# Transformer layer with two attention kinds and product-key expert routing

A Trainium2 kernel in Tile, and a series of changes to it. Each change is traced through the code, then its result is given.

The kernel takes 512 tokens of width 1024 as four blocks of 128: it projects them, runs eight softmax heads and eight heads of a second attention per block, projects out, normalizes, and routes each token to experts. Expert rows for blocks 0 and 1 are fetched by indirect DMA, and blocks 2 and 3 go through all experts densely with one-hot gates. The work is written as Python generators whose steps `run`, `mix` and `go` interleave; inside `tc.manual_schedule()` the order of the code is kept, and elsewhere ready work may be reordered. Many of the weights stream through the four slots of tag `w`, and PSUM is split into single banks such as `a`, `b`, `tr`, `m0` to `m2` and two of `h`. Semaphore waits come from the tracked reads and writes of each tile.

## The inputs

The reference program's inputs, by name, type and shape:

~~~text
x: float32 [1, 512, 1024]
w_in: float32 [1, 1024, 3072]
w_out: float32 [1, 1024, 1024]
ln1_g: float32 [1, 1024]
ln1_b: float32 [1, 1024]
peer_wq: float32 [1, 1024, 2048]
peer_sub_keys: float32 [1, 8, 2, 128, 128]
peer_u: float32 [1, 16384, 1024]
peer_v: float32 [1, 16384, 1024]
ln2_g: float32 [1, 1024]
ln2_b: float32 [1, 1024]
~~~

## The kernel

This version passes the check below. Parts that the changes do not touch are left out, as marked.

~~~python
from contextlib import ExitStack
from itertools import cycle
import numpy as np
import concourse.bass as bass
import concourse.tile as tile
from concourse import mybir
from concourse._compat import with_exitstack
F32 = mybir.dt.float32
F32R = mybir.dt.float32r
BF16 = mybir.dt.bfloat16
I32 = mybir.dt.int32
U32 = mybir.dt.uint32
AF = mybir.ActivationFunctionType
OP = mybir.AluOpType
AX = mybir.AxisListType
PSUM = bass.MemoryType.PSUM
P = 128
S = 512
D = 1024
KD = D // P
NT = S // P
HD = 64
NH = 8
PH = 8
TOPK = 16
NSEL = PH * TOPK
ALPHA = float(np.float32(2.0 ** 0.25))
EPS = 1e-5
NEG = -1.0e30
FMIN = -3.0e38
CUTS = [16, 8, 5, 4, 3, 2, 2, 2] + [1] * 8
OFFS = [sum(CUTS[:i]) for i in range(16)]
NCAND = sum(CUTS)
# ... lines 34 to 58 left out
PARTS = (0,), (1, 2, 3)
SPAN = slice(0, P), slice(P, S)
ND = S - 2 * P
GRP = 16
NG32 = ND // GRP
CG = 8
TG = 4
LEAD = 30
KT = 6
MIXB = (6, 4, 4)
PRE0 = 72
QGATH = 3
QH = 2
PRE1 = 7
GSTEP = 24
GBUF = 3
GB1, GB2, GB3 = 5, 4, 2
NG = 4 * P
GEND = P - 8
WBUF = 4
GST = 64
MAGIC = 12582912.0
PRE = 2 * P - 8
@with_exitstack
def build(ctx, nc, tc, a):
    def open_pool(stack, name, side, bufs=1, space=None):
        kw = {"space": space} if space is not None else {}
        return stack.enter_context(tc.tile_pool(name=name, bufs=bufs, side=side, **kw))
# ... lines 87 to 104 left out
    def high(pool, src, shape, nm, bufs=2):
        hi = pool.tile(shape, F32R, name=nm + "h", bufs=bufs)
        lo = pool.tile(shape, F32R, name=nm + "l", bufs=bufs)
        nc.scalar.activation(hi, src, AF.Copy)
        return hi, lo
    def low(src, parts):
        nc.vector.tensor_sub(parts[1], src, parts[0].bitcast(F32))
    def mm3(ps, ah, al, bh, bl, first, last, **kw):
        nc.tensor.matmul(ps, ah, bh, start=first, stop=False, **kw)
        nc.tensor.matmul(ps, ah, bl, start=False, stop=False, **kw)
        nc.tensor.matmul(ps, al, bh, start=False, stop=last, **kw)
    def wload(src, shape):
        w = wst.tile(shape, F32, name="w", bufs=WBUF)
        nc.sync.dma_start(w, src)
        parts = high(wsp, w, shape, "w")
        low(w, parts)
        return parts
    mm_banks = cycle(("m0", "m1", "m2"))
    def bank(nm):
        if nm == "mm":
            nm = next(mm_banks)
        return (ps_h if nm == "h" else ps_f).tile([P, 512], F32, name=nm, bufs=2 if nm == "h" else 1)
    def half_stats(r, st, i):
        nc.vector.bn_stats(st[:, i], r[:, i * 512:(i + 1) * 512])
    def stats_tile():
        return keep.tile([P, 2, 6], F32, name="st", bufs=4)
    def stats(st):
        s_ = stats_steps(st)
        next(s_)
        return next(s_)
    def stats_steps(st):
        mv = keep.tile([P, 2], F32, name="mv", bufs=2)
        nc.vector.bn_aggr(mv, st.rearrange("p a b -> p (a b)"))
        w = keep.tile([P, 4], F32, name="lw", bufs=2)
        nc.vector.tensor_scalar_add(w[:, 0:1], mv[:, 1:2], EPS)
        nc.scalar.activation(w[:, 1:2], w[:, 0:1], AF.Ln)
        nc.scalar.activation(w[:, 2:3], w[:, 1:2], AF.Exp, scale=-0.5)
        yield mv
        nc.vector.tensor_mul(w[:, 3:4], w[:, 2:3], w[:, 2:3])
# ... lines 144 to 146 left out
        yield mv, w[:, 2:3]
    def transpose4(src, nm="tr"):
        tr = bank(nm).rearrange("p (j t) -> p j t", j=4)
        for j in range(4):
            nc.tensor.transpose(tr[:, j], src[:, j * P:(j + 1) * P], ident)
        return tr
    nc.scalar.preload_act_table_set("natural_log_exp_and_others")
    ones = const.tile([P, 1], F32, name="ones")
    nc.vector.memset(ones, 1.0)
    x2 = keep.tile([P, NT, D], F32, name="x2")
    gate0 = keep.tile([P, NSEL], F32, name="gate0")
    eidx = [[keep.tile([P, NSEL // 2], I32, name=f"eidx{t}{e}") for e in range(2)] for t in range(2)]
    hg = keep.tile([P, NSEL], F32, name="hg")
    gate1 = keep.tile([P, NSEL], F32, name="gate1")
    hg1 = keep.tile([P, NSEL], F32, name="hg1")
    gd = tc.dram_tile([P, P // CG - 1, NG32 - 1, CG, GRP], F32, name="gd")
    xh = xsp.tile([P, KD, S - P], F32R, name="x2h")
    xl = xsp.tile([P, KD, S - P], F32R, name="x2l")
    x0f = xsp.tile([P, KD, P], F32, name="x0f")
    o0f = xsp.tile([P, KD, P], F32, name="o0f")
    kA = qkv.tile([P, 4, S], F32, name="kA")
    kB = qkv.tile([P, 4, S], F32, name="kB")
    qA, qB = {}, {}
    v = qkv.tile([P, NT, D], F32, name="v")
    ident = const.tile([P, P], F32, name="c_ident")
    cs = qw.tile([P, NT, 32], F32, name="c_cs")
    small = const.tile([P, 48 + P], F32, name="c_small")
    iota = small[:, 48:]
    smallb = const.tile([P, 48], BF16, name="smallb")
    def xs(tb, k):
        sl = slice((tb - 1) * P, tb * P)
        return xh[:, k, sl], xl[:, k, sl]
    def split_x(k, t):
        nc.scalar.activation(xh[:, k], t, AF.Copy)
        nc.vector.tensor_sub(xl[:, k], t, xh[:, k].bitcast(F32))
    def rotary(q, tb):
        c_ = cs[:, tb, None, :]
        t1 = qw.tile([P, NH, 16], F32, name="t1")
        t2 = qw.tile([P, NH, 16], F32, name="t2")
        nc.vector.tensor_mul(t1, q[:, :, 0:16], c_[:, :, 0:16].to_broadcast([P, NH, 16]))
        nc.vector.tensor_mul(t2[:, :, 0:8], q[:, :, 8:16], c_[:, :, 16:24].to_broadcast([P, NH, 8]))
        nc.vector.tensor_mul(t2[:, :, 8:16], q[:, :, 0:8], c_[:, :, 24:32].to_broadcast([P, NH, 8]))
        nc.vector.tensor_add(q[:, :, 0:16], t1, t2)
    def turn(q, dst):
        tr = bank("tr").rearrange("p (j t) -> p j t", j=4)
        for j in range(4):
            nc.tensor.transpose(tr[:, j], q[:, 2 * j:2 * j + 2].rearrange("p h d -> p (h d)"), ident)
        nc.scalar.activation(dst, tr, AF.Copy)
    GROUPS = ("rot", kA, 1.0), ("tok", 0, 1.0), ("rot", qA, -0.125), ("t", kB, 1.0), ("t", qB, 0.125), ("tok", 512, 1.0)
    def target(g, pair):
        dst = GROUPS[g][1]
        if isinstance(dst, dict):
            dst[pair] = qkv.tile([P, 4, len(PARTS[pair]) * P], F32, name=f"q{'AB'[dst is qB]}{pair}")
            return dst[pair]
        return dst if isinstance(dst, int) else dst[:, :, SPAN[pair]]
    def scaled(tb, kind, scale, ps):
        q = qw.tile([P, NH, HD], F32, name="q", bufs=2)
        nc.scalar.activation(q.rearrange("p h d -> p (h d)"), ps, AF.Copy, scale=scale)
        if kind == "rot":
            rotary(q, tb)
        return q
    def place_tok(tb, kind, dst, scale, ps):
        if kind == "tok":
            nc.scalar.activation(v[:, tb, dst:dst + 512], ps, AF.Copy)
            return
        turn(scaled(tb, kind, scale, ps), dst)
    def project_block0():
        late = {}
        n = 0
        for g, (kind, _, scale) in enumerate(GROUPS):
            dst = target(g, 0)
            ps = bank("mm")
            wd, kn = (256, 4) if kind == "t" else (512, 2)
            for i in range(4):
                ch, kq = (i // 2, i % 2) if kind == "t" else (0, i)
                w = wst.tile([P, kn, wd], F32, name="w", bufs=WBUF)
                src = a["w_in"][g, i].rearrange("p (k c) -> p k c", k=kn)
                if g == i == 0:
                    for k in range(2):
                        (nc.scalar, nc.sync)[k].dma_start(w[:, k], src[:, k])
                        (nc.sync, nc.scalar)[k].dma_start(x0f[:, 2 * k:2 * k + 2], a["x0T"][:, 2 * k:2 * k + 2])
                    nc.sync.dma_start(x0f[:, 4:], a["x0T"][:, 4:])
                else:
                    nc.sync.dma_start(w, src)
                for k in range(kn):
                    kk = kn * kq + k
                    nc.tensor.matmul(ps[:, ch * wd:(ch + 1) * wd], x0f[:, kk], w[:, k], start=kk == 0, stop=kk == KD - 1)
                n += 1
                if n in late:
                    turn(*late.pop(n))
                yield
            if g == 0:
                for t, n_ in ((ident, "c_ident"), (cs, "c_cs"), (small, "c_small")):
                    nc.gpsimd.dma_start(t, a[n_])
            if kind == "tok":
                place_tok(0, kind, dst, scale, ps)
            else:
                late[n + (2 if kind == "rot" else 1)] = scaled(0, kind, scale, ps), dst
    def project_in():
        tbs = PARTS[1]
        n = len(tbs)
        for g, (kind, _, scale) in enumerate(GROUPS):
            dst = target(g, 1)
            pst = None if kind == "t" else [bank("mm") for _ in range(n)]
            wd, kn = (256, 4) if kind == "t" else (512, 2)
            for i in range(4):
                ch, kq = (i // 2, i % 2) if kind == "t" else (0, i)
                if g == 0:
                    for k in range(2):
                        t = qw.tile([P, 3 * P], F32, name="xt", bufs=2)
                        nc.sync.dma_start(t, a["xT"][:, 2 * kq + k, P:])
                        split_x(2 * kq + k, t)
                wh, wl = wload(a["w_in"][g, i].rearrange("p (k c) -> p k c", k=kn), [P, kn, wd])
                if g == i == 0:
                    yield
                if kind == "t" and kq == 0:
                    pst = [bank("mm") for _ in range(2)]
                for k in range(kn):
                    kk = kn * kq + k
                    if kind == "t":
                        for j in range(2):
                            sl = slice(j * P, (j + 1) * P)
                            mm3(pst[j][:, :n * P], wh[:, k, sl], wl[:, k, sl], xh[:, kk], xl[:, kk], kk == 0, kk == KD - 1)
                    else:
                        for t in range(n):
                            mm3(pst[t], *xs(tbs[t], kk), wh[:, k], wl[:, k], kk == 0, kk == KD - 1)
                    if k < kn - 1:
                        yield
                if kind == "t" and kq == 1:
                    for j in range(2):
                        nc.scalar.activation(dst[:, 2 * ch + j], pst[j][:, :n * P], AF.Copy, scale=scale)
                yield
            if kind != "t":
                for t in range(n):
                    place_tok(tbs[t], kind, dst if kind == "tok" else dst[:, :, t * P:(t + 1) * P], scale, pst[t])
    def group(tb):
        st = {"po": bank("h")}
        for n_ in ("nm", "z", "rz"):
            st[n_] = work.tile([P, NH], F32, name=n_, bufs=3)
        return st
    def head_a(tb, h, st, tag):
        n = (tb + 1) * P
        rows = slice((h % 2) * 64, (h % 2) * 64 + 64)
        ps = bank(tag)
        nc.tensor.matmul(ps[:, :n], qA[tb > 0][rows, h // 2, max(tb - 1, 0) * P:max(tb, 1) * P], kA[rows, h // 2, :n], start=True, stop=True)
        yield
        s_ = work.tile([P, 512], F32, name="su", bufs=5)
        nc.vector.tensor_tensor_reduce(s_[:, :n], ps[:, :n], maska[:, (3 - tb) * P:], 1.0, 3.0e38,
                                       op0=OP.add, op1=OP.min, accum_out=st["nm"][:, h:h + 1])
        yield
        nc.scalar.activation(s_[:, :n], s_[:, :n], AF.Exp, bias=st["nm"][:, h:h + 1], scale=-1.0, accum_out=st["z"][:, h:h + 1])
        yield
        tr = ps.rearrange("p (b t) -> p b t", b=4)
        for kb in range(tb + 1):
            nc.tensor.transpose(tr[:, kb], s_[:, kb * P:(kb + 1) * P], ident)
        yield
        pT = s_.rearrange("p (b t) -> p b t", b=4)
        nc.scalar.activation(pT[:, :tb + 1], tr[:, :tb + 1], AF.Copy)
        yield
        for kb in range(tb + 1):
            nc.tensor.matmul(st["po"][:, h * HD:(h + 1) * HD], pT[:, kb], v[:, kb, h * HD:(h + 1) * HD], start=kb == 0, stop=kb == tb)
        yield
    def head_b(tb, h, st, tag):
        n = (tb + 1) * P
        rows = slice((h % 2) * 64, (h % 2) * 64 + 64)
        ps = bank(tag).rearrange("p (b t) -> p b t", b=4)
        for kb in range(tb + 1):
            nc.tensor.matmul(ps[:, kb], kB[rows, h // 2, kb * P:(kb + 1) * P], qB[tb > 0][rows, h // 2, max(tb - 1, 0) * P:max(tb, 1) * P],
                             start=kb == 0, stop=False, skip_group_check=True)
        nc.tensor.matmul(ps[:, tb], identb, maskb, start=False, stop=True, skip_group_check=True)
        yield
        zf = ps.rearrange("p b t -> p (b t)")[:, :n]
        u = work.tile([P, 512], F32, name="su", bufs=5)
        nc.scalar.activation(u[:, :n], zf, AF.Abs)
        nc.scalar.activation(u[:, :n], u[:, :n], AF.Exp, scale=-1.0)
        nc.scalar.activation(u[:, :n], u[:, :n], AF.Ln, bias=ones)
        yield
        nc.vector.scalar_tensor_tensor(u[:, :n], zf, 0.0, u[:, :n], op0=OP.max, op1=OP.add)
        yield
        nc.tensor.matmul(zf, tri, u[:, :n], start=False, stop=tb == 0, skip_group_check=True)
        for j in range(1, tb + 1):
            nc.tensor.matmul(zf[:, :n - j * P], mones, u[:, j * P:n], start=False, stop=j == tb, skip_group_check=True)
        yield
        nc.scalar.activation(u[:, :n], zf, AF.Exp)
        yield
        at = u.rearrange("p (b t) -> p b t", b=4)
        for kb in range(tb + 1):
            nc.tensor.matmul(st["po"][:, h * HD:(h + 1) * HD], at[:, kb], v[:, kb, 512 + h * HD:512 + (h + 1) * HD], start=kb == 0, stop=kb == tb)
        yield
    def close_a(st):
        o = work.tile([P, 512], F32, name="o", bufs=3)
        nc.vector.reciprocal(st["rz"], st["z"])
        nc.vector.tensor_mul(o.rearrange("p (h d) -> p h d", h=NH), st["po"].rearrange("p (h d) -> p h d", h=NH), st["rz"][:, :, None].to_broadcast([P, NH, HD]))
        return o
    def close_b(st):
        o = work.tile([P, 512], F32, name="o", bufs=3)
        nc.scalar.activation(o, st["po"], AF.Copy)
        return o
    def heads(tb, done, one, close, k0):
        st = group(tb)
        for h in range(NH):
            for _ in one(tb, h, st, next(tags)):
                pass
            yield
        done.append((close(st), tb, k0))
    def heads_a(tb, done):
        return heads(tb, done, head_a, close_a, 0)
    def heads_b(tb, done):
        return heads(tb, done, head_b, close_b, 4)
    def xcol(tb, ks):
        return x1[:, ks] if tb == 1 else xf[:, ks, (tb - 2) * P:(tb - 1) * P]
    def place(done):
        for o, tb, k0 in done:
            tr = transpose4(o)
            if tb:
                nc.scalar.activation(xcol(tb, slice(k0, k0 + 4)), tr, AF.Copy)
                continue
            nc.scalar.activation(o0f[:, k0:k0 + 4], tr, AF.Copy)
        done.clear()
    def epilogue(kind, tb, st):
        o = (close_a if kind == "a" else close_b)(st)
        yield
        place([(o, tb, 0 if kind == "a" else 4)])
        yield
    def four_a(g, st, tag):
        ps = bank(tag).rearrange("p (i t) -> p i t", i=4)
        hs = slice(g, NH, 2)
        rows = slice(g * 64, g * 64 + 64)
        for i in range(4):
            nc.tensor.matmul(ps[:, i], qA[0][rows, i], kA[rows, i, :P], start=True, stop=True)
        yield
        u, w = (work.tile([P, 512], F32, name="su", bufs=5).rearrange("p (i t) -> p i t", i=4) for _ in range(2))
        nc.vector.tensor_add(u, ps, maska[:, None, 3 * P:].to_broadcast([P, 4, P]))
        nc.vector.tensor_reduce(st["nm"][:, hs], u, axis=AX.X, op=OP.min)
        nc.vector.tensor_sub(u, u, st["nm"][:, hs, None].to_broadcast([P, 4, P]))
        nc.scalar.activation(u, u, AF.Exp, scale=-1.0)
        nc.vector.reduce_sum(st["z"][:, hs], u, axis=AX.X)
        yield
        for i in range(4):
            nc.tensor.transpose(ps[:, i], u[:, i], ident)
        yield
        nc.scalar.activation(w, ps, AF.Copy)
        yield
        for i in range(4):
            h = 2 * i + g
            nc.tensor.matmul(st["po"][:, h * HD:(h + 1) * HD], w[:, i], v[:, 0, h * HD:(h + 1) * HD], start=True, stop=True)
        yield
    def four_b(g, st, tag):
        zf = bank(tag)
        ps = zf.rearrange("p (i t) -> p i t", i=4)
        rows = slice(g * 64, g * 64 + 64)
        for i in range(4):
            nc.tensor.matmul(ps[:, i], kB[rows, i, :P], qB[0][rows, i], start=i == 0, stop=False, skip_group_check=True)
        for i in range(4):
            nc.tensor.matmul(ps[:, i], identb, maskb, start=False, stop=False, skip_group_check=True)
        yield
        u = work.tile([P, 512], F32, name="su", bufs=5)
        nc.scalar.activation(u, zf, AF.Abs)
        nc.scalar.activation(u, u, AF.Exp, scale=-1.0)
        nc.scalar.activation(u, u, AF.Ln, bias=ones)
        nc.vector.scalar_tensor_tensor(u, zf, 0.0, u, op0=OP.max, op1=OP.add)
        yield
        nc.tensor.matmul(zf, tri, u, start=False, stop=True, skip_group_check=True)
        nc.scalar.activation(u, zf, AF.Exp)
        yield
        for i in range(4):
            h = 2 * i + g
            nc.tensor.matmul(st["po"][:, h * HD:(h + 1) * HD], u[:, i * P:(i + 1) * P], v[:, 0, 512 + h * HD:512 + (h + 1) * HD], start=True, stop=True)
        yield
    def x0(ks):
        return x0f[:, ks]
    def until(main, side, ratio):
        n = 0
        for _ in main:
            n += 1
            while n >= ratio:
                n -= ratio
                next(side, None)
    def chain(*steps):
        for s_ in steps:
            yield from s_
    def run(*steps):
        ratio = steps[-1] if isinstance(steps[-1], tuple) else (1,) * len(steps)
        for _ in mix(*steps[:len(ratio)], ratio):
            pass
    def mix(*steps):
        ratio = steps[-1]
        live = [(s_, r) for s_, r in zip(steps, ratio)]
        while live:
            for s_, r in list(live):
                for _ in range(r):
                    if next(s_, s_) is s_:
                        live.remove((s_, r))
                        break
                    yield
    def head(steps, n):
        for _ in range(n):
            if next(steps, steps) is steps:
                return
            yield
    sts = {}
    top, topi = {}, {}
    def add_out(tb, c, ps):
        sl = slice(c * 512, (c + 1) * 512)
        nc.vector.scalar_tensor_tensor(x2[:, tb, sl], x2[:, tb, sl], ALPHA, ps, op0=OP.mult, op1=OP.add)
        if c == 0:
            sts[tb] = stats_tile()
        half_stats(x2[:, tb], sts[tb], c)
    def wraw(src, shape):
        w = wst.tile(shape, F32, name="w", bufs=WBUF)
        nc.sync.dma_start(w, src)
        return w
    def first_out(kq):
        for c in range(2):
            if c not in psf:
                psf[c] = bank(("h", "mm")[c])
            w = wraw(a["w_out"][c, kq], [P, 2, 512])
            for k in range(2):
                kk = 2 * kq + k
                nc.tensor.matmul(psf[c], o0f[:, kk], w[:, k], start=kk == 0, stop=kk == KD - 1)
            if kq == 3:
                add_out(0, c, psf[c])
            yield
    psf = {}
    wo, ln1 = {}, []
    def load_out():
        for c in range(2):
            for kq in range(4):
                wo[c, kq] = wop.tile([P, 2, 512], F32, name=f"wo{c}{kq}")
                nc.scalar.dma_start(wo[c, kq], a["w_out"][c, kq])
                yield
        for n in ("ln1_g", "ln1_b"):
            ln1.append(wop.tile([P, D], F32, name=n))
            nc.scalar.dma_start(ln1[-1], a[n].to_broadcast([P, D]))
            yield
    def project_out(tb):
        for c in range(2):
            ps = bank(("m2", "tr")[c])
            for kq in range(4):
                for k in range(2):
                    kk = 2 * kq + k
                    nc.tensor.matmul(ps, xcol(tb, kk), wo[c, kq][:, k], start=kk == 0, stop=kk == KD - 1)
                yield
            if c == 0:
                yield
            add_out(tb, c, ps)
    def normalize(tb):
        t = [] if tb == 0 else ln1
        if tb == 0:
            for n in ("ln1_g", "ln1_b"):
                t.append(wst.tile([P, D], F32, name="w", bufs=WBUF))
                nc.sync.dma_start(t[-1], a[n].to_broadcast([P, D]))
        r = x2[:, tb]
        s_ = stats_steps(sts[tb])
        mv = next(s_)
        halves = [slice(g * 512, (g + 1) * 512) for g in range(2)]
        for sl in halves:
            nc.vector.scalar_tensor_tensor(r[:, sl], r[:, sl], mv[:, 0:1], t[0][:, sl], op0=OP.subtract, op1=OP.mult)
        if tb:
            yield
        mv, rs = next(s_)
        for sl in halves:
            nc.vector.scalar_tensor_tensor(r[:, sl], r[:, sl], rs, t[1][:, sl], op0=OP.mult, op1=OP.add)
        yield
        for g in range(2):
            tr = transpose4(r[:, g * 512:(g + 1) * 512], "a" if g and tb == 0 else "tr")
            ks = slice(4 * g, 4 * g + 4)
            if tb:
                nc.scalar.activation(xcol(tb, ks), tr, AF.Copy)
            else:
                nc.scalar.activation(x0(ks), tr, AF.Copy)
        yield
    def topk16(tb, i, sc):
        for _ in topk_ops(tb, i, sc):
            pass
    def topk_ops(tb, i, sc):
        s2 = rq.tile([P, P], F32, name="s2", bufs=3)
        nc.vector.max(top[tb][:, i, 0:8], sc)
        yield
        nc.vector.max_index(topi[tb][:, i, 0:8], top[tb][:, i, 0:8], sc)
        yield
        nc.vector.match_replace(s2, top[tb][:, i, 0:8], sc, FMIN)
        yield
        nc.vector.max(top[tb][:, i, 8:16], s2)
        yield
        nc.vector.max_index(topi[tb][:, i, 8:16], top[tb][:, i, 8:16], s2)
        yield
    def keys(c):
        skT = rq.tile([P, 2, P], F32, name="skT", bufs=2)
        nc.sync.dma_start(skT, a["skT"][:, 2 * c:2 * c + 2])
        return skT
    def tops(tbs):
        for tb in tbs:
            p = r1 if tb == 1 else rp
            top[tb] = p.tile([P, 16, 16], F32, name=f"top{tb}")
            topi[tb] = p.tile([P, 16, 16], U32, name=f"topi{tb}")
    def query_first():
        tops((0,))
        ws = [wraw(a["peer_wq"][:, 0, kh], [P, 4, 256]) for kh in range(2)]
        for c in range(8):
            skT = keys(c)
            sc = rq.tile([P, 3, P], F32, name="sc", bufs=2)
            for j in range(2):
                sl = slice(j * P, (j + 1) * P)
                ps = bank("h")[:, :P]
                for kk in range(KD):
                    nc.tensor.matmul(ps, ws[kk // 4][:, kk % 4, sl], x0(kk), start=kk == 0, stop=kk == KD - 1)
                qT = rq.tile([P, 3 * P], F32, name="qT", bufs=2)[:, :P]
                nc.scalar.activation(qT, ps, AF.Copy)
                psc = bank("ab"[j])[:, :P]
                nc.tensor.matmul(psc, qT, skT[:, j], start=True, stop=True)
                nc.scalar.activation(sc[:, j], psc, AF.Copy)
            if c < 7:
                ws = [wraw(a["peer_wq"][:, c + 1, kh], [P, 4, 256]) for kh in range(2)]
            for j in range(2):
                topk16(0, 2 * c + j, sc[:, j])
            yield
    wqt, skt, qps, qts, scs = {}, {}, {}, {}, {}
    def load_q(c):
        if c < 8:
            for kh in range(2):
                wqt[c, kh] = wq.tile([P, 4, 256], F32, name="wq", bufs=4)
                nc.sync.dma_start(wqt[c, kh], a["peer_wq"][:, c, kh])
            skt[c] = keys(c)
    def q_mm(it, tbs):
        c, j = it // 2, it % 2
        fresh = it not in qps
        if fresh:
            qps[it] = bank("ab"[j])[:, :3 * P]
        for kk in range(KD):
            w = wqt[c, kk // 4][:, kk % 4, j * P:(j + 1) * P]
            rows = [(slice(P, 3 * P), xf[:, kk])] if 2 in tbs else []
            if 1 in tbs:
                rows.append((slice(0, P), x1[:, kk]))
            for n, (sl, x_) in enumerate(rows):
                nc.tensor.matmul(qps[it][:, sl], w, x_, start=fresh and kk == n == 0, stop=kk == KD - 1, skip_group_check=True)
    def q_copy(it):
        qts[it] = rq.tile([P, 3 * P], F32, name="qT", bufs=2)
        nc.scalar.activation(qts[it], qps.pop(it), AF.Copy)
    def q_scores(it):
        qT, skT = qts.pop(it), skt[it // 2]
        psc = bank(("m0", "m1")[it % 2])[:, :3 * P]
        for t in range(3):
            sl = slice(t * P, (t + 1) * P)
            nc.tensor.matmul(psc[:, sl], qT[:, sl], skT[:, it % 2], start=True, stop=True)
        scs[it] = rq.tile([P, 3, P], F32, name="sc", bufs=3)
        nc.scalar.activation(scs[it].rearrange("p t n -> p (t n)"), psc, AF.Copy)
    def route_steps(tb, h0=0, n=PH):
        hs = slice(h0, h0 + n)
        ks = slice(h0 * 16, (h0 + n) * 16)
        NK = n * 16
        def rt(shape, nm, dt=F32):
            return rq.tile(shape, dt, name=nm, bufs=1)
# ... lines 600 to 612 left out
        def best_ops(h):
            c2 = rq.tile([P, NCAND], F32, name="c2", bufs=2)
# ... lines 615 to 646 left out
        HS = H2 * 16
        big = [P, H2, 16, 16]
        for e in range(n // H2):
            sl = slice(e * HS, (e + 1) * HS)
            geb = rt([P, HS, 16], "eq", BF16)
            nc.vector.tensor_tensor(geb, posb[:, sl, None].to_broadcast([P, HS, 16]), smallb[:, None, 0:16].to_broadcast([P, HS, 16]), op=OP.is_ge)
            yield
            ge = (rq if tb else wst).tile([P, HS, 16], F32, name="w", bufs=1 if tb else WBUF)
# ... lines 655 to 668 left out
        for e in range(n // H2):
            sl = slice(e * HS, (e + 1) * HS)
            eq = rt([P, HS, 16], "eq", BF16)
            nc.vector.tensor_tensor(eq, bob[:, sl, None].to_broadcast([P, HS, 16]), smallb[:, None, 32:48].to_broadcast([P, HS, 16]), op=OP.is_equal)
# ... lines 673 to 680 left out
        if tb < 2:
            for e in range(h0 // H2, (h0 + n) // H2):
                sl = slice(e * HS - h0 * 16, (e + 1) * HS - h0 * 16)
                nc.vector.scalar_tensor_tensor(eidx[tb][e], i1[:, sl], float(P), i2[:, sl], op0=OP.mult, op1=OP.add)
            return
        tr = bank("tr").rearrange("p (j t) -> p j t", j=4)
        for j, s_ in enumerate((i1, i2, gt_.rearrange("p h k -> p (h k)"))):
            nc.tensor.transpose(tr[:, j], s_, ident)
        s1 = rp.tile([P, P], BF16, name="s1", bufs=2)
        sg = rp.tile([P, 2, P], F32, name="sg", bufs=2)
        nc.scalar.activation(s1, tr[:, 0], AF.Copy)
        nc.scalar.activation(sg, tr[:, 1:3], AF.Copy)
        gate[tb] = s1, sg
        yield
    def load_x2():
        for tb in range(NT):
            nc.sync.dma_start(x2[:, tb], a["x"][tb * P:(tb + 1) * P])
            yield
# ... lines 699 to 702 left out
    def gather(n):
        tb, kind, j = n // (2 * P), n // P % 2, n % P
        if n < PRE0:
            pool, nm, more = g3, "g3", GB3
        else:
            pool, nm, more = (g2[0], "g2", GB2) if g2 else (None, None, 0)
        if n % (GB1 + more) < GB1:
            pool, nm, more = gat, "g", GB1
        u = pool.tile([P, D], F32, name=nm, bufs=more)
        nc.gpsimd.indirect_dma_start(out=u, out_offset=None, in_=a["peer_v" if kind else "peer_u"],
                                     in_offset=bass.IndirectOffsetOnAxis(ap=eidx[tb][j // 64][:, j % 64:j % 64 + 1], axis=0))
        return u
    def gather_use(n, u):
        tb, kind, j = n // (2 * P), n // P % 2, n % P
        gate_, hs = sets[tb]
        x = x2[:, tb]
        if kind == 0:
            nc.vector.scalar_tensor_tensor(u, u, 1.0, x, op0=OP.mult, op1=OP.mult, accum_out=hs[:, j:j + 1])
            if j == P - 1:
                nc.scalar.activation(hs, hs, AF.Gelu)
                nc.vector.tensor_scalar_mul(x, x, ALPHA)
            return
        if j == 0:
            nc.vector.tensor_mul(hs, hs, gate_)
        if j == 1:
            nc.vector.tensor_scalar_mul(yg[0], u, hs[:, j:j + 1])
        else:
            acc = (x, yg[0])[j % 2]
            nc.vector.scalar_tensor_tensor(acc, u, hs[:, j:j + 1], acc, op0=OP.mult, op1=OP.add)
        if kind and j == P - 1:
            nc.vector.tensor_add(x, x, yg[0])
    done = issued = 0
    limit = 0
    def gathers(n):
        nonlocal done, issued
        while done < n:
            ahead_ = GB1 + (GB2 if g2 else GB3 if issued < PRE0 else 0)
            while issued < min(done + ahead_ - 1, limit):
                gus[issued] = gather(issued)
                issued += 1
            gather_use(done, gus.pop(done))
            done += 1
            yield
    pb = project_block0()
    with tc.manual_schedule():
        run(head(pb, 12))
    def wcl(name, shape):
        t = work.tile(shape, F32, name=name, bufs=1)
        nc.gpsimd.dma_start(t, a[name])
        return t
    maska = wcl("c_maska", [P, NT * P])
    tri = wcl("c_tri", [P, P])
    maskbf = work.tile([P, 512], F32, name="su", bufs=5)[:, :P]
    nc.gpsimd.dma_start(maskbf, a["c_maskb"])
    identb = work.tile([P, P], BF16, name="identb", bufs=1)
    nc.vector.tensor_copy(identb, ident)
    nc.vector.tensor_copy(smallb, small[:, :48])
    maskb = work.tile([P, P], BF16, name="maskb", bufs=1)
    nc.vector.tensor_copy(maskb, maskbf)
    mones = work.tile([P, P], F32, name="mones", bufs=1)
# ... lines 763 to 765 left out
    NS = len(steps)
    hot1, hot, hot2, gps, stages = {}, {}, {}, {}, {}
    def one_hot_b(s):
        if s < NS:
            tb, t = steps[s]
            hot1[s] = gb.tile([P, P, TG], BF16, name="o1b", bufs=GBUF)
            nc.vector.tensor_tensor(hot1[s], gate[tb][0][:, None, t:t + TG].to_broadcast([P, P, TG]), iob, op=OP.is_equal)
    def one_hot_2(s):
        if s < NS:
            tb, t = steps[s]
            hot2[s] = gb.tile([P, TG, P], F32, name="o2")
            nc.vector.tensor_tensor(hot2[s], gate[tb][1][:, 0, t:t + TG, None].to_broadcast([P, TG, P]),
                                    iota[:, None, :].to_broadcast([P, TG, P]), op=OP.is_equal)
    def gated(s):
        if s < NS:
            tb, t = steps[s]
            o1b = hot1.pop(s)
            hot[s] = gb.tile([P, TG, P], F32, name="o1", bufs=GBUF)
            for j in range(TG):
                nc.scalar.activation(hot[s][:, j], o1b[:, :, j], AF.Copy, scale=gate[tb][1][:, 1, t + j:t + j + 1])
    def g_mm(s):
        o1, o2 = hot.pop(s), hot2.pop(s)
        gps[s] = bank(("a", "b", "mm", "mm", "mm")[s % 5])
        for j in range(TG):
            nc.tensor.matmul(gps[s][:, j * P:(j + 1) * P], o2[:, j], o1[:, j], start=True, stop=True)
    def g_out(s):
        gi, t0 = s * TG // GRP, s * TG % GRP
        if t0 == 0:
            stages[0] = stg.tile([P, P, GRP], F32, name="stage") if gi < NG32 - 1 else glast
        nc.scalar.activation(stages[0][:, :, t0:t0 + TG], gps.pop(s).rearrange("p (j i) -> p i j", j=TG), AF.Copy)
        if t0 + TG == GRP and gi < NG32 - 1:
            for i, e in ((CG, GST), (GST, P)):
                nc.sync.dma_start(gd[:, i // CG - 1:e // CG - 1, gi], stages[0][:, i:e].rearrange("p (g c) t -> p g c t", c=CG))
            nc.scalar.activation(gts[0][:, gi], stages[0][:, :CG], AF.Copy)
    def load_u(c):
        if c < P:
            us[c] = wst.tile([P, KD, P], F32, name="w", bufs=WBUF)
            nc.sync.dma_start(us[c], a["uT"][c])
    def gelu(c, ps):
        if c % 2 == 0:
            gls[c // 2] = up.tile([P, 2, ND], F32, name="gl", bufs=LEAD // 2 + 2)
        nc.scalar.activation(gls[c // 2][:, c % 2], ps[:, :ND], AF.Gelu)
    hps = {}
    def h_part(c, k0, k1):
        if k0 == 0:
            hps[c] = ps_h.tile([P, 512], F32, name="h", bufs=2)
        for k in range(k0, k1):
            nc.tensor.matmul(hps[c][:, :ND], us[c][:, k], xf[:, k], start=k == 0, stop=k == KD - 1)
        if k1 == KD:
            del us[c]
    def h_mm(c):
        if c < P:
            h_part(c, 0, KD)
            gelu(c, hps.pop(c))
    ahead = iter([(c, k) for c in range(LEAD) for k in range(KD)])
    def run_ahead(n):
# ... lines 822 to 832 left out
        if out is not None:
            gelu(out, hps.pop(out))
    proj = project_in()
    xload = load_x2()
    with tc.manual_schedule():
        def go(steps, n=1):
            run(head(steps, n))
        st = group(0)
        a0, a1 = (four_a(g, st, "ab"[g]) for g in range(2))
        go(pb, 2)
        go(a0)
        go(a1)
        go(a0)
        go(a1)
        go(pb, 2)
        go(a0)
        go(pb)
        go(a0)
        go(a1)
        go(pb)
        go(a0)
        go(a1)
        go(pb)
        go(a1)
        go(pb)
        place([(close_a(st), 0, 0)])
        go(xload)
        go(pb, 2)
        st = group(0)
        b0, b1 = (four_b(g, st, "ab"[g]) for g in range(2))
        go(b0)
        go(b1)
        go(b0)
        go(b1)
        run(pb)
        pf = chain(*(first_out(kq) for kq in range(4)))
        go(b0)
        go(pf)
        go(b1)
        go(pf)
        go(b0)
        go(b1)
        o = close_b(st)
        next(proj)
        go(pf, 2)
        run(xload)
        place([(o, 0, 4)])
        run(pf)
        norm = normalize(0)
        next(norm)
        go(proj, 2)
        run(norm)
    tags = cycle("ab")
    first = query_first()
    run(head(first, 4))
    run(first, route_steps(0, 0, 4), (1, 6))
    rest = []
    limit = PRE0 + GB1 - 1
    early = gathers(PRE0)
    until(mix(route_steps(0, 4, 4), head(early, PRE1), (2, 1)), proj, 1)
    run(head(early, 12), head(proj, 8), (3, 2))
    run(early, proj, chain(*(heads_a(tb, rest) for tb in PARTS[1])), MIXB)
    qws.close()
    rqs.close()
    xf = open_pool(ctx, "xfp", "right").tile([P, KD, 2 * P], F32, name="xf")
    g2.append(open_pool(ctx, "g2", "right"))
    yg.append(g2[0].tile([P, D], F32, name="yg"))
# ... lines 900 to 902 left out
    x1 = open_pool(wqs, "x1p", "right").tile([P, KD, P], F32, name="x1")
# ... lines 904 to 906 left out
    gs = gathers(NG)
    place(rest)
    def load_g(c):
        if c < P and c % CG == 0:
            gts[c // CG] = gtp.tile([P, NG32 - 1, CG, GRP], F32, name="gt")
            if c:
                nc.sync.dma_start(gts[c // CG], gd[:, c // CG - 1])
    def load_v(c):
        if c >= P:
            return
        vs[c] = vq.tile([P, D], F32, name="v", bufs=3)
        nc.sync.dma_start(vs[c], a["peer_v"][c * P:(c + 1) * P])
    with tc.manual_schedule():
        def take(n):
            for _ in head(gs, n):
                pass
        tasks = [("b", tb, h) for tb in (3, 2, 1) for h in range(NH)]
        NTASK = len(tasks)
        live, sts_, after = {}, {}, []
        fill = iter(())
        lo_ = load_out()
        for i in range(-1, NTASK + 2):
            def go(j):
                if 0 <= j < NTASK:
                    next(live[j])
# ... lines 932 to 950 left out
            if i >= 2:
                go(i - 2)
                kind, tb, h = tasks[i - 2]
                if h == NH - 1:
                    after.append(epilogue(kind, tb, sts_[tb]))
            if (fill_at := {NH + 3: 3, 2 * NH + 3: 2}.get(i)):
                fill = chain(fill, project_out(fill_at), normalize(fill_at))
            if i == 2 * NH:
                for c in range(3):
                    load_u(c)
# ... lines 961 to 1004 left out
        glast = open_pool(ctx, "gls", "left").tile([P, P, GRP], F32, name="glast")
# ... lines 1006 to 1009 left out
        iob = gb.tile([P, P, TG], BF16, name="iob", bufs=1)
# ... lines 1011 to 1044 left out
        def split_v(c, part=3):
            if c < P:
                if part & 1:
                    k = c % 3 if c >= P - 9 else 0
                    if k:
                        pool, nm, n = ((gat, "g", GB1), (g2[0], "g2", GB2))[k - 1]
                        vsp[c] = [pool.tile([P, D], F32R, name=nm, bufs=n) for _ in range(2)]
                    else:
                        vsp[c] = [vp.tile([P, D], F32R, name="v" + s_, bufs=3) for s_ in "hl"]
# ... lines 1054 to 1070 left out
        yps = [[ps_y.tile([P, 512], F32, name=f"y{t}{h}") for h in range(2)] for t in range(2)]
        def act_prep(c, n, part=3):
            if part & 1:
# ... lines 1074 to 1077 left out
                if c >= P - 12:
                    ah, al = (up.tile([P, 2, ND], F32R, name="gl", bufs=LEAD // 2 + 2) for _ in range(2))
                else:
                    hl = vp.tile([P, 2, 2 * ND], F32R, name="a", bufs=2)
# ... lines 1082 to 1089 left out
        def y_mm(t, c, halves=(0, 1)):
            ah, al = (x_[:, t * P:(t + 1) * P] for x_ in acts[c])
            vh, vl = vsp[c]
            terms = (ah, vh), (ah, vl), (al, vh)
            for n, (s_, w_) in enumerate(terms):
                for hf in halves:
                    nc.tensor.matmul(yps[t][hf], s_, w_[:, hf * 512:(hf + 1) * 512],
                                     start=c == 0 and n == 0, stop=c == P - 1 and n == len(terms) - 1)
        def final(tb):
# ... lines 1099 to 1105 left out
            else:
                y = wst.tile([P, D], F32, name="w", bufs=WBUF)
# ... lines 1108 to 1121 left out
        def spent(b, e):
            return 0.16 * (e - b) + 0.84 * max(0, min(e, P - LEAD) - b)
        pre = done
        nxt = {"v": 1, "a": 2, "l": 3}
        def upto(kind, last, use):
            now = list(range(nxt[kind], min(last, P - 1) + 1))
            nxt[kind] += len(now)
            for c in now:
                use(c)
            return now
        def upto_a(last):
            now = []
            while nxt["a"] <= min(last, P - 1):
                c = nxt["a"]
                n = 2
                nxt["a"] += n
                act_prep(c, n, 1)
                now.append((c, n))
            return now
        def split_all(c):
            ext = max(0, c - (P - 11))
            nv = upto("v", min(c + 5, c + 1 + (c > P - LEAD) + ext), lambda k: split_v(k, 1))
            na = upto_a(c + 1 + max(0, ext - 1))
            for k in nv:
                split_v(k, 2)
            for k in na:
                act_prep(*k, 2)
        for c in range(P - KT):
# ... lines 1150 to 1163 left out
            if c == P - LEAD:
# ... lines 1165 to 1167 left out
                for n in ("ln2_g", "ln2_b"):
                    ln2.append(wst.tile([P, D], F32, name="w", bufs=WBUF))
# ... lines 1170 to 1179 left out
def by_tile(w, g):
    if g in (3, 4):
        return w.reshape(2, 4, P, 2, 256).transpose(3, 0, 2, 1, 4).reshape(4, P, 1024)
    return w.reshape(4, 2, P, 512).transpose(0, 2, 1, 3).reshape(4, P, 1024)
# ... lines 1184 to 1202 left out
def kernel(**inputs):
    import concourse.bacc as bacc
    from concourse.bass_utils import run_bass_kernel_spmd
    nc = bacc.Bacc("TRN2", target_bir_lowering=False, num_devices=1)
    arrays = layout(inputs)
    aps = {n: nc.dram_tensor(n, v.shape, mybir.dt.from_np(v.dtype), kind="ExternalInput").ap() for n, v in arrays.items()}
    aps["out"] = nc.dram_tensor("out", (S, D), F32, kind="ExternalOutput").ap()
    with tile.TileContext(nc) as tc:
        build(nc, tc, aps)
    r = run_bass_kernel_spmd(nc, [arrays], core_ids=[0])
    return r.results[0]["out"].reshape(1, S, D)
~~~

## The check

Each version is built for the chip and then run in the instruction-level simulator with its race detector on. The run must end, and the outputs must be finite and agree with the reference within bounds. A version can fail by a data race (a PSUM bank conflict among them), a semaphore race, a deadlock, NaN or inf, wrong values, a read of memory that it has not written, or a refusal by the build. The simulator fills memory that was never written with NaN and refuses most reads of bytes that still belong to an earlier tile. Tile gives a tile its slot at its first write; tiles of one tag take their slots in the order in which the code first writes them, while other ready work may be reordered; a deadlock over slots is found when the kernel is built.

## Change 1, to the kernel above

~~~diff
--- before.py
+++ after.py
@@ -370,10 +370,10 @@
         yield
     def four_a(g, st, tag):
         ps = bank(tag).rearrange("p (i t) -> p i t", i=4)
-        hs = slice(g, NH, 2)
-        rows = slice(g * 64, g * 64 + 64)
+        hs = slice(4 * g, 4 * g + 4)
         for i in range(4):
-            nc.tensor.matmul(ps[:, i], qA[0][rows, i], kA[rows, i, :P], start=True, stop=True)
+            rows = slice(i % 2 * 64, i % 2 * 64 + 64)
+            nc.tensor.matmul(ps[:, i], qA[0][rows, 2 * g + i // 2], kA[rows, 2 * g + i // 2, :P], start=True, stop=True)
         yield
         u, w = (work.tile([P, 512], F32, name="su", bufs=5).rearrange("p (i t) -> p i t", i=4) for _ in range(2))
         nc.vector.tensor_add(u, ps, maska[:, None, 3 * P:].to_broadcast([P, 4, P]))
@@ -388,15 +388,15 @@
         nc.scalar.activation(w, ps, AF.Copy)
         yield
         for i in range(4):
-            h = 2 * i + g
+            h = 4 * g + i
             nc.tensor.matmul(st["po"][:, h * HD:(h + 1) * HD], w[:, i], v[:, 0, h * HD:(h + 1) * HD], start=True, stop=True)
         yield
     def four_b(g, st, tag):
         zf = bank(tag)
         ps = zf.rearrange("p (i t) -> p i t", i=4)
-        rows = slice(g * 64, g * 64 + 64)
         for i in range(4):
-            nc.tensor.matmul(ps[:, i], kB[rows, i, :P], qB[0][rows, i], start=i == 0, stop=False, skip_group_check=True)
+            rows = slice(i % 2 * 64, i % 2 * 64 + 64)
+            nc.tensor.matmul(ps[:, i], kB[rows, 2 * g + i // 2, :P], qB[0][rows, 2 * g + i // 2], start=i == 0, stop=False, skip_group_check=True)
         for i in range(4):
             nc.tensor.matmul(ps[:, i], identb, maskb, start=False, stop=False, skip_group_check=True)
         yield
@@ -410,8 +410,16 @@
         nc.scalar.activation(u, zf, AF.Exp)
         yield
         for i in range(4):
-            h = 2 * i + g
+            h = 4 * g + i
             nc.tensor.matmul(st["po"][:, h * HD:(h + 1) * HD], u[:, i * P:(i + 1) * P], v[:, 0, 512 + h * HD:512 + (h + 1) * HD], start=True, stop=True)
+        yield
+        o = work.tile([P, 512], F32, name="o", bufs=3)
+        nc.scalar.activation(o[:, :256], st["po"][:, 256 * g:256 * g + 256], AF.Copy)
+        yield
+        tr = bank("tr").rearrange("p (j t) -> p j t", j=4)
+        for j in range(2):
+            nc.tensor.transpose(tr[:, j], o[:, j * P:(j + 1) * P], ident)
+        nc.scalar.activation(o0f[:, 4 + 2 * g:6 + 2 * g], tr[:, :2], AF.Copy)
         yield
     def x0(ks):
         return x0f[:, ks]
@@ -744,8 +752,7 @@
             done += 1
             yield
     pb = project_block0()
-    with tc.manual_schedule():
-        run(head(pb, 12))
+    run(head(pb, 12))
     def wcl(name, shape):
         t = work.tile(shape, F32, name=name, bufs=1)
         nc.gpsimd.dma_start(t, a[name])
@@ -871,17 +878,20 @@
         go(b1)
         go(pf)
         go(b0)
+        go(pf)
+        go(b0)
         go(b1)
-        o = close_b(st)
+        go(b1)
         next(proj)
-        go(pf, 2)
-        run(xload)
-        place([(o, 0, 4)])
+        go(pf)
+        go(b0)
+        go(b1)
         run(pf)
         norm = normalize(0)
         next(norm)
         go(proj, 2)
         run(norm)
+    run(xload)
     tags = cycle("ab")
     first = query_first()
     run(head(first, 4))
~~~

The change gives each call of `four_a` and `four_b` four consecutive heads, lets `four_b` copy and transpose its half into `o0f`, reorders the steps, and takes `head(pb, 12)` and `run(xload)` out of manual scheduling. Two things are to be checked: whether `rows`, `hs`, `v` and `st["po"]` select one head throughout, and whether `o0f[:, 4:8]` is written before `first_out` reads it.

`turn` puts head 2j in partitions 0-63 and head 2j+1 in partitions 64-127 of column j. The new `rows` and column `2 * g + i // 2` therefore select head 4g+i. `hs`, `v` and `st["po"]` use the same numbers, so one head is kept throughout. The sixth steps of `b0` and `b1` write `o0f[:, 4:6]` and `o0f[:, 6:8]` before `run(pf)`, where `first_out(2)` and `first_out(3)` first read them. Both places hold.

In `a0`'s first step the stationary operand `qA[0][rows, 2 * g + i // 2]` starts at partition 0 for i = 0 and at partition 64 for i = 1. `ps[:, 0]` and `ps[:, 1]` are 128 fp32 columns each of one 2 KiB bank, tag `a`, on all 128 partitions. The PSUM page of the Trainium skill says that unordered TensorE writes from different row tiles of one tiling mode to one bank and quadrant collide. The two matmuls are neighbours on PE with no wait between them, so they race. `four_b`'s score loop repeats the fault, but runs later.

Verdict: it fails with a data race.

Result: the version failed with a data race.

~~~text
PsumBankConflict: PSUM bank conflict (core 0): PE WRITE(a_243) and the earlier PE WRITE(a_243) both use PSUM bank 6, partitions 0-31, and nothing orders them: the earlier instruction is PE instruction #41 and engine PE is only synchronized with PE instructions through #40. PSUM collision: two Tensor Engine matmuls from different row tiles (stationary operands at SBUF partitions 0 and 64, tiling mode 64x128) write the same PSUM bank quadrant (partitions 0-127 and 0-127) without ordering. The PE array runs different row tiles of one tiling mode concurrently; on trn2 this is NRT error 1004 (PSUM_COLLISION) at 4 or more fp32 columns per matmul and silently wrong sums at 1-2 columns. Order the two with a semaphore wait, or put them on different banks. (neuron-cc's scheduler fences such pairs, in a pass concourse does not run; Tile serializes the accesses to each PSUM bank.)
[cut]
~~~

## Change 2, to the kernel above

~~~diff
--- before.py
+++ after.py
@@ -388,15 +388,15 @@
         nc.scalar.activation(w, ps, AF.Copy)
         yield
         for i in range(4):
-            h = 2 * i + g
+            h = 4 * g + i
             nc.tensor.matmul(st["po"][:, h * HD:(h + 1) * HD], w[:, i], v[:, 0, h * HD:(h + 1) * HD], start=True, stop=True)
         yield
     def four_b(g, st, tag):
         zf = bank(tag)
         ps = zf.rearrange("p (i t) -> p i t", i=4)
-        rows = slice(g * 64, g * 64 + 64)
         for i in range(4):
-            nc.tensor.matmul(ps[:, i], kB[rows, i, :P], qB[0][rows, i], start=i == 0, stop=False, skip_group_check=True)
+            rows = slice(i % 2 * 64, i % 2 * 64 + 64)
+            nc.tensor.matmul(ps[:, i], kB[rows, 2 * g + i // 2, :P], qB[0][rows, 2 * g + i // 2], start=i == 0, stop=False, skip_group_check=True)
         for i in range(4):
             nc.tensor.matmul(ps[:, i], identb, maskb, start=False, stop=False, skip_group_check=True)
         yield
@@ -410,8 +410,16 @@
         nc.scalar.activation(u, zf, AF.Exp)
         yield
         for i in range(4):
-            h = 2 * i + g
+            h = 4 * g + i
             nc.tensor.matmul(st["po"][:, h * HD:(h + 1) * HD], u[:, i * P:(i + 1) * P], v[:, 0, 512 + h * HD:512 + (h + 1) * HD], start=True, stop=True)
+        yield
+        o = work.tile([P, 512], F32, name="o", bufs=3)
+        nc.scalar.activation(o[:, :256], st["po"][:, 256 * g:256 * g + 256], AF.Copy)
+        yield
+        tr = bank("tr").rearrange("p (j t) -> p j t", j=4)
+        for j in range(2):
+            nc.tensor.transpose(tr[:, j], o[:, j * P:(j + 1) * P], ident)
+        nc.scalar.activation(o0f[:, 4 + 2 * g:6 + 2 * g], tr[:, :2], AF.Copy)
         yield
     def x0(ks):
         return x0f[:, ks]
@@ -744,8 +752,7 @@
             done += 1
             yield
     pb = project_block0()
-    with tc.manual_schedule():
-        run(head(pb, 12))
+    run(head(pb, 12))
     def wcl(name, shape):
         t = work.tile(shape, F32, name=name, bufs=1)
         nc.gpsimd.dma_start(t, a[name])
@@ -871,17 +878,20 @@
         go(b1)
         go(pf)
         go(b0)
+        go(pf)
+        go(b0)
         go(b1)
-        o = close_b(st)
+        go(b1)
         next(proj)
-        go(pf, 2)
-        run(xload)
-        place([(o, 0, 4)])
+        go(pf)
+        go(b0)
+        go(b1)
         run(pf)
         norm = normalize(0)
         next(norm)
         go(proj, 2)
         run(norm)
+    run(xload)
     tags = cycle("ab")
     first = query_first()
     run(head(first, 4))
~~~

The change renumbers heads in `four_a`'s last matmuls and throughout `four_b`, lets `four_b` write its half of `o0f`, reorders the steps, and moves `head(pb, 12)` and `run(xload)` out of manual scheduling. Two things are to be checked: whether each step of `b0` and `b1` that writes `o0f` precedes the `first_out` reading it, and whether `w[:, i]` in `four_a` belongs to head `h`.

Each of `b0` and `b1` now has six steps, and the sixth writes `o0f[:, 4 + 2 * g:6 + 2 * g]`. Four `go(pf)` calls come before those two steps; they are `first_out(0)` and `first_out(1)`, which read columns 0 to 3. `run(pf)` follows and reads columns 4 to 7, so the writes come first.

In `four_a` the scores still take partitions `g * 64` onward of column i, which is head 2i+g, while `h` is 4g+i. They agree only at heads 0 and 7, so six heads weight another head's `v`. That fault is one of values and shows only when the finished output is compared.

The race detector stops the run before that. In `b0`'s first step `kB[rows, 2 * g + i // 2, :P]` is stationary, at partition 0 for i = 0 and at partition 64 for i = 1. Both matmuls write 128 columns of the one bank `a` on all 128 partitions. They are consecutive on PE with no wait between, and different row tiles of one tiling mode run concurrently, so the two writes collide.

Verdict: it fails with a data race.

Result: the version failed with a data race.

~~~text
PsumBankConflict: PSUM bank conflict (core 0): PE WRITE(a_362) and the earlier PE WRITE(a_362) both use PSUM bank 6, partitions 0-31, and nothing orders them: the earlier instruction is PE instruction #105 and engine PE is only synchronized with PE instructions through #102. PSUM collision: two Tensor Engine matmuls from different row tiles (stationary operands at SBUF partitions 0 and 64, tiling mode 64x128) write the same PSUM bank quadrant (partitions 0-127 and 0-127) without ordering. The PE array runs different row tiles of one tiling mode concurrently; on trn2 this is NRT error 1004 (PSUM_COLLISION) at 4 or more fp32 columns per matmul and silently wrong sums at 1-2 columns. Order the two with a semaphore wait, or put them on different banks. (neuron-cc's scheduler fences such pairs, in a pass concourse does not run; Tile serializes the accesses to each PSUM bank.)
[cut]
~~~

## Change 3, to the kernel above

~~~diff
--- before.py
+++ after.py
@@ -744,8 +744,7 @@
             done += 1
             yield
     pb = project_block0()
-    with tc.manual_schedule():
-        run(head(pb, 12))
+    run(head(pb, 12))
     def wcl(name, shape):
         t = work.tile(shape, F32, name=name, bufs=1)
         nc.gpsimd.dma_start(t, a[name])
@@ -875,13 +874,13 @@
         o = close_b(st)
         next(proj)
         go(pf, 2)
-        run(xload)
         place([(o, 0, 4)])
         run(pf)
         norm = normalize(0)
         next(norm)
         go(proj, 2)
         run(norm)
+    run(xload)
     tags = cycle("ab")
     first = query_first()
     run(head(first, 4))
~~~

The change takes the first twelve steps of `project_block0` out of manual scheduling and moves `run(xload)` from inside the second manual block to after it. Two things are to be checked: whether the `w` slots and `mm` banks of `head(pb, 12)` can be released in order under automatic scheduling, and whether every slice of `x2` is loaded before its first reader.

`head(pb, 12)` runs groups 0, 1 and 2, with four `w` tiles each, through the four slots of `WBUF`. Tiles 5 to 12 wait for the two matmuls that read the tile four places earlier. Those matmuls need their own `w`, `x0f`, which the first step loads in full, and a bank. The groups take `m0`, `m1` and `m2`, once each, so no bank is awaited. The one `turn` in this stretch uses one `tr` and one `q`, made from group 0's sums and `cs`; `ident` and `cs` are loaded without a shared slot. Every release rests on earlier work, and no circle can form.

`load_x2` loads one block per step. `go(xload)` inside the manual block still loads `x2[:, 0]` before `add_out(0, c, psf[c])` and `normalize(0)` read it. The moved `run(xload)` loads blocks 1 to 3. `query_first` reads `x0f`, and `gathers(PRE0)` has n below 72, hence tb = 0. `project_out` reads `x1` or `xf`, which are created further down, so its `add_out` follows the loads in the code and waits for them.

Verdict: it passes the check.

Result: the version passed the check.

## Change 4, on top of change 3

~~~diff
--- before.py
+++ after.py
@@ -231,17 +231,11 @@
                 for k in range(kn):
                     kk = kn * kq + k
                     nc.tensor.matmul(ps[:, ch * wd:(ch + 1) * wd], x0f[:, kk], w[:, k], start=kk == 0, stop=kk == KD - 1)
-                n += 1
-                if n in late:
-                    turn(*late.pop(n))
                 yield
             if g == 0:
                 for t, n_ in ((ident, "c_ident"), (cs, "c_cs"), (small, "c_small")):
                     nc.gpsimd.dma_start(t, a[n_])
-            if kind == "tok":
-                place_tok(0, kind, dst, scale, ps)
-            else:
-                late[n + (2 if kind == "rot" else 1)] = scaled(0, kind, scale, ps), dst
+            place_tok(0, kind, dst, scale, ps)
     def project_in():
         tbs = PARTS[1]
         n = len(tbs)
~~~

The change stops using the `late` dictionary in `project_block0` and calls `place_tok` at the end of every group, so `turn` follows `scaled` at once. Two things are to be checked: whether `ident` and `q` are written before `turn` transposes with them, and whether `qA[0]`, `kA`, `qB[0]` and `kB` are filled before `four_a` and `four_b` read them.

At the end of group 0 the loop issues the loads of `ident`, `cs` and `small`, and then reaches `place_tok(0, kind, dst, scale, ps)`. There `scaled` writes `q` by an activation and `rotary`, and only afterwards does `turn` transpose `q` against `ident`. Both writes precede the read in the code, so the tracked dependencies make the transposes wait. Each `turn` fills `tr` and empties it with its own activation, so successive uses of that single bank never overlap.

The code behind a group's fourth yield runs on the next call of `pb`. Call 5, inside `head(pb, 12)`, fills block 0's part of `kA`. Call 13 is the first of the opening `go(pb, 2)`; it fills `qA[0]`, and `go(a0)` follows. Call 17 ends group 3 and fills `kB`. Call 21 ends group 4 and fills `qB[0]`; it belongs to the `go(pb, 2)` placed before `b0` and `b1` are started. Each operand is filled ahead of its first reader, with the same `dst` and `scale` as the delayed `turn` had.

Verdict: it passes the check.

Result: the version passed the check.

## Change 5, on top of change 3

~~~diff
--- before.py
+++ after.py
@@ -257,8 +257,6 @@
                         nc.sync.dma_start(t, a["xT"][:, 2 * kq + k, P:])
                         split_x(2 * kq + k, t)
                 wh, wl = wload(a["w_in"][g, i].rearrange("p (k c) -> p k c", k=kn), [P, kn, wd])
-                if g == i == 0:
-                    yield
                 if kind == "t" and kq == 0:
                     pst = [bank("mm") for _ in range(2)]
                 for k in range(kn):
~~~

The change removes the yield after the first `wload` in `project_in`, so `next(proj)` also issues the first `mm3` calls and later steps shift by one. Two things are to be checked: whether `heads_a` still reads `qA`, `kA` and `v` after `project_in` writes them, and whether the banks of `pst` are free when `next(proj)` first writes them, given `psf[1]`.

With one yield fewer, every call of `next` on `proj` reaches a point at or beyond the one it reached in the version it starts from. The writes of `qA`, `kA` and `v` move earlier against `heads_a`, never later, so the first place holds.

`project_block0` takes `m0`, `m1`, `m2` twice, and `first_out(0)` then takes `m0` for `psf[1]` and writes it before `next(proj)`. `pst` gets `m1`, `m2` and `m0`, each with one slot. `next(proj)` now issues `mm3` for t = 0, 1, 2, and at t = 2 the matmul needs `m0`, which `psf[1]` holds.

That slot is released after `add_out(0, c, psf[c])` with c = 1 in `first_out(3)`. The matmuls it needs come from `go(pf, 2)` and `run(pf)`, and under manual scheduling they stand behind the waiting matmul on PE. Their weights pile up as well: `first_out(1)` and `first_out(2)` fill all four `w` slots, and the next load waits. PE waits for `m0`, and `m0` waits for PE: a deadlock.

Verdict: it deadlocks.

Result: the version deadlocked.

~~~text
DeadlockException: Deadlock detected!
Tile skT_650 (needed by I-651, InstDMACopy from kernel.py::534) is waiting for a slot of tag 'skT' (without tag= or offset=, a tile's tag is its name) of pool 'rq' (bufs=2); all of that tag's slots are held by skT_556, skT_603.
Tile m0_425 (needed by I-446, InstMatmult from kernel.py::113) is waiting for a slot of tag 'm0' (without tag= or offset=, a tile's tag is its name) of pool 'ps_f' (bufs=1); all of that tag's slots are held by m0_408.
Tile w_471 (needed by I-472, InstDMACopy from kernel.py::455) is waiting for a slot of tag 'w' (without tag= or offset=, a tile's tag is its name) of pool 'wst' (bufs=4); all of that tag's slots are held by w_449, w_453, w_463, w_467.
If the tiles on a line above must be live at the same time, raise bufs= for their tag or give some of them another tag.
[cut]
~~~

## Change 6, on top of change 3

~~~diff
--- before.py
+++ after.py
@@ -388,7 +388,7 @@
         nc.scalar.activation(w, ps, AF.Copy)
         yield
         for i in range(4):
-            h = 2 * i + g
+            h = 4 * g + i
             nc.tensor.matmul(st["po"][:, h * HD:(h + 1) * HD], w[:, i], v[:, 0, h * HD:(h + 1) * HD], start=True, stop=True)
         yield
     def four_b(g, st, tag):
~~~

The change sets `h` to `4 * g + i` instead of `2 * i + g` in the last matmul loop of `four_a`. Two things are to be checked: whether the probabilities in `w[:, i]` come from the head whose `v` columns they multiply, and whether the sums in `st["z"]` line up with the columns of `st["po"]` that `close_a` divides.

`turn` transposes `q[:, 2 * j:2 * j + 2]`, so partitions 0-63 of column j hold head 2j and partitions 64-127 hold head 2j+1. `four_a` takes `rows = slice(g * 64, g * 64 + 64)` of column i, so `ps[:, i]`, `u[:, i]` and `w[:, i]` belong to head 2i+g. The changed loop multiplies them by the `v` columns of head 4g+i. For g = 0 heads 0, 2, 4, 6 meet the values of heads 0, 1, 2, 3, and for g = 1 heads 1, 3, 5, 7 meet those of heads 4, 5, 6, 7. Only heads 0 and 7 agree.

The sums go to `st["z"][:, hs]` with `hs = slice(g, NH, 2)`, so column h of `st["z"]` still belongs to head h. `close_a` divides block h of `st["po"]` by it. Block 1, for instance, holds head 2's exponentials times head 1's values, divided by head 1's sum. All eight blocks are written once, so nothing is unwritten or racing, but six of eight softmax heads of block 0 carry wrong values into the output.

Verdict: it gives wrong values.

Result: the version gave wrong values.

~~~text
output 0 (1, 512, 1024): relative error 2.879e-02 (under 2e-2 is asked for); farthest at (0, 12, 918): 1.6454006433486938 for 1.2748165130615234
~~~

## Change 7, on top of change 3

~~~diff
--- before.py
+++ after.py
@@ -870,11 +870,14 @@
         go(b1)
         go(pf)
         go(b0)
+        go(pf)
+        go(b0)
         go(b1)
-        o = close_b(st)
+        go(b1)
         next(proj)
-        go(pf, 2)
-        place([(o, 0, 4)])
+        go(pf)
+        go(b0)
+        go(b1)
         run(pf)
         norm = normalize(0)
         next(norm)
~~~

The change removes `close_b(st)` and its `place` call for block 0 and puts further `go(b0)`, `go(b1)` and `go(pf)` steps in their stead. Two things are to be checked: whether `go` on `b0` or `b1` is harmless once that generator has ended, and whether `o0f[:, 4:8]` is written before `first_out` multiplies it.

`four_b` has four yields, so its fourth `go` runs the `st["po"]` matmuls and the fifth ends the generator. In `head`, `next(steps, steps) is steps` then returns, `mix` removes that entry, and `run` finishes. A sixth `go` takes the same path. The extra `go(b0)` and `go(b1)` issue no instruction and are harmless in themselves.

`first_out(kq)` multiplies `o0f[:, kk]` for kk = 2kq and 2kq+1, in two steps per kq. For block 0, `place` copies its transpose to `o0f[:, k0:k0 + 4]`. The remaining call `place([(close_a(st), 0, 0)])` has k0 = 0 and fills columns 0 to 3. The call with k0 = 4, which filled columns 4 to 7 from `close_b(st)`, is the one that the diff deletes.

The four `go(pf)` calls are kq = 0 and kq = 1 and read columns 0 to 3. `run(pf)` then begins `first_out(2)`, whose first matmul takes `o0f[:, 4]`. The second attention's result still sits in `st["po"]`, so this matmul reads memory of `o0f` that was never written.

Verdict: it reads memory that it has not written, or goes out of bounds.

Result: the version read memory that it had not written, or went out of bounds.

~~~text
RuntimeError: Attempt to read data for sbuf tensor o0f_115 (id: 19) accessed memory that's uninitialized
~~~

## Change 8, on top of change 3

~~~diff
--- before.py
+++ after.py
@@ -410,8 +410,16 @@
         nc.scalar.activation(u, zf, AF.Exp)
         yield
         for i in range(4):
-            h = 2 * i + g
+            h = 4 * g + i
             nc.tensor.matmul(st["po"][:, h * HD:(h + 1) * HD], u[:, i * P:(i + 1) * P], v[:, 0, 512 + h * HD:512 + (h + 1) * HD], start=True, stop=True)
+        yield
+        o = work.tile([P, 512], F32, name="o", bufs=3)
+        nc.scalar.activation(o[:, :256], st["po"][:, 256 * g:256 * g + 256], AF.Copy)
+        yield
+        tr = bank("tr").rearrange("p (j t) -> p j t", j=4)
+        for j in range(2):
+            nc.tensor.transpose(tr[:, j], o[:, j * P:(j + 1) * P], ident)
+        nc.scalar.activation(o0f[:, 4 + 2 * g:6 + 2 * g], tr[:, :2], AF.Copy)
         yield
     def x0(ks):
         return x0f[:, ks]
~~~

The change sets `h` to `4 * g + i` in `four_b`'s last matmul loop and appends steps that copy half of `st["po"]` and transpose it into `o0f`. Two things are to be checked: whether the weights in `u` belong to the head whose `v` columns they multiply, and whether `o0f[:, 4:8]` holds block 0's complete output before `first_out` reads it.

`four_b` forms `ps[:, i]` from `kB[rows, i, :P]` and `qB[0][rows, i]` with `rows = slice(g * 64, g * 64 + 64)`. `turn` keeps heads 2j and 2j+1 in the two halves of column j, so `u[:, i * P:(i + 1) * P]` holds head 2i+g. The loop now multiplies it by the `v` columns of head 4g+i and stores it in that head's block of `st["po"]`. The two numbers agree only for heads 0 and 7. Heads 2, 4, 6 weight the values of heads 1, 2, 3, and heads 1, 3, 5 weight those of heads 4, 5, 6.

The manual block calls `go(b0)` and `go(b1)` four times each, and the fourth stops at the yield behind the `st["po"]` matmuls. The appended steps, five and six, never run. `o = close_b(st)` and `place([(o, 0, 4)])` still fill `o0f[:, 4:8]` before `run(pf)` reaches `first_out(2)`, so every column is written in time. What they copy is the mixed `st["po"]`: six of the eight heads are wrong, and block 0 leaves with wrong values.

Verdict: it gives wrong values.

Result: the version gave wrong values.

~~~text
output 0 (1, 512, 1024): relative error 3.822e-02 (under 2e-2 is asked for); farthest at (0, 89, 893): -1.912460446357727 for -1.4209755659103394
~~~
